# A change to a kernel

A Trainium2 kernel in Tile for eight cores. Each change is traced through the code before it is run; then its result is given, and at the end why.

## The inputs

From the reference program:

~~~python
D_MODEL = 1024
BATCH = 1
SEQ = 256
DEPTH = 1
ATTN_HEADS = 8
HEAD_DIM = 64
ATTN_WIDTH = ATTN_HEADS * HEAD_DIM
CONV_GROUPS = 8
CONV_CH = D_MODEL - ATTN_WIDTH
MIX_WIDTH = ATTN_WIDTH + CONV_CH
IN_COLS = 3 * ATTN_WIDTH + 2 * CONV_CH
CONV_KERNEL = 31
MOBA_BLOCK = 256
MOBA_TOPK = 3
Q_CHUNK = 128
NUM_BUCKETS = 32
MAX_DISTANCE = 128
D_FF = -(-8 * D_MODEL // (3 * 256)) * 256
RMS_EPS = 1e-6
LN_EPS = 1e-5
NEG_INF = -1e30
ATTN_SCALE = HEAD_DIM ** -0.5
kernel_name = 'hymba_moba_conformer_block'
_drawn_inputs = setup_float32
def setup_float32(seed: int = 0) -> dict:
    key = jax.random.key(0)
    ks = jax.random.split(key, 16)
    f32 = jnp.float32
    nrm = lambda k, shape, scale: jax.random.normal(k, shape, f32) * scale
    return {
        'x': jax.random.normal(ks[0], (BATCH, SEQ, D_MODEL), f32),
        'mix_norm_g': 1.0 + nrm(ks[1], (DEPTH, D_MODEL), 0.02),
        'w_in': nrm(ks[2], (DEPTH, D_MODEL, IN_COLS), D_MODEL ** -0.5),
        'rel_bias': nrm(ks[3], (NUM_BUCKETS, ATTN_HEADS), 0.5),
        'conv_w': nrm(ks[4], (DEPTH, CONV_KERNEL, CONV_CH), CONV_KERNEL ** -0.5),
        'conv_b': nrm(ks[5], (DEPTH, CONV_CH), 0.02),
        'conv_ln_g': 1.0 + nrm(ks[6], (DEPTH, CONV_CH), 0.02),
        'conv_ln_b': nrm(ks[7], (DEPTH, CONV_CH), 0.02),
        'w_out': nrm(ks[8], (DEPTH, MIX_WIDTH, D_MODEL), MIX_WIDTH ** -0.5),
        'ffn_norm_g': 1.0 + nrm(ks[9], (DEPTH, D_MODEL), 0.02),
        'w_gate': nrm(ks[10], (DEPTH, D_MODEL, D_FF), D_MODEL ** -0.5),
        'w_up': nrm(ks[11], (DEPTH, D_MODEL, D_FF), D_MODEL ** -0.5),
        'w_down': nrm(ks[12], (DEPTH, D_FF, D_MODEL), D_FF ** -0.5),
        'final_norm_g': 1.0 + nrm(ks[13], (D_MODEL,), 0.02),
    }
def setup_float32(seed=0):
    import zlib
    import numpy as np
    out = dict(_drawn_inputs(seed))
    spreads = {}
    factors = {'mix_norm_g': 4.926,
     'conv_b': 9.284,
     'conv_ln_g': 16.941,
     'conv_ln_b': 17.611,
     'ffn_norm_g': 4.177,
     'final_norm_g': 7.515}
    for name, (base, spread) in spreads.items():
        noise = np.random.default_rng([zlib.crc32(name.encode()), seed]).standard_normal(out[name].shape)
        drawn = base * np.exp(spread * noise) if base else spread * noise
        out[name] = __import__('jax').numpy.asarray(drawn.astype(out[name].dtype))
    for name, factor in factors.items():
        out[name] = (out[name] * factor).astype(out[name].dtype)
    return out
def setup_inputs():
    return {k: jnp.asarray(v).astype(jnp.bfloat16) for k, v in setup_float32(0).items()}
~~~

## The kernel

This version passes the check below. Lines that stand in the diff are not repeated here, as marked.

~~~python
import contextlib
import math
import ml_dtypes
import numpy as np
import concourse.bass as bass
from concourse import mybir
from concourse.kernels.custom_comms.operand import DstId, remote_transfer
from concourse.libnrt import PhysicalAddress, get_dma_mask_from_physical, logical_to_physical_core_id
BF = mybir.dt.bfloat16
F32 = mybir.dt.float32
ACT = mybir.ActivationFunctionType
OP = mybir.AluOpType
AX = mybir.AxisListType
AXES = ("core_a", "core_b", "hbm")
ALL = [list(range(8))]
NEG = -1e30
def input_shard_spec():
    return {
        "rel_bias": (None, AXES),
        "conv_w": (None, None, AXES),
        "conv_b": (None, AXES),
        "conv_ln_g": (None, AXES),
        "conv_ln_b": (None, AXES),
        "w_out": (None, None, AXES),
        "ffn_norm_g": (None, AXES),
        "w_gate": (None, None, AXES),
        "w_up": (None, None, AXES),
        "w_down": (None, AXES, None),
    }
def _bucket(d):
    if d < 16:
        return d
    v = 16 + int(np.float32(np.log(np.float32(d) / np.float32(16))) / np.float32(math.log(8.0)) * np.float32(16))
# ... lines 34 to 55 stand in the diff
            tc.add_manual_dep(inst.ins, e.ins.name,
                              mybir.DependencyInfo(mybir.DependencyClass.Sync, mybir.DependencyReason.DATA),
                              reason="load pacing")
    with tc.sbuf_pool(name="sb", bufs=1) as sb, tc.psum_pool(name="pp", bufs=7) as pp, \
            tc.psum_pool(name="pd", bufs=1) as pdm, \
            nc.allow_non_contiguous_dma(reason="small vectors and head slices"):
        def T(name, shape, dt=F32):
            return sb.tile(shape, dt, name=name)
# ... lines 64 to 87 stand in the diff
            nc.sync.dma_start(out=xt[:, 1], in_=ins["x"][0, 128:256, :])
# ... lines 89 to 157 stand in the diff
                    i2[:].unsqueeze(1).to_broadcast([128, hi - lo, 64]),
                    wt[:, lo:hi].unsqueeze(2).to_broadcast([128, hi - lo, 64]),
                    OP.mult,
                )
            def xpose(i, lo, n):
                ps = P("ps_xT", BF)
                for k in range(n):
                    nc.tensor.transpose(ps[:, 128 * k:128 * k + 128], xt[:, i, 128 * (lo + k):128 * (lo + k) + 128], ident)
                return ps
            def evict(i, lo, n, ps):
                nc.vector.tensor_tensor(
                    xT[:, lo:lo + n, 128 * i:128 * i + 128],
                    ps[:, 0:128 * n].rearrange("p (k t) -> p k t", k=n),
                    g1[:, lo:lo + n].unsqueeze(2).to_broadcast([128, n, 128]),
                    OP.mult,
# ... lines 173 to 230 stand in the diff
            def gather(name, src, **pat):
                cc.remote_dma_broadcast_einops(coll_tiles[name][:], src, remote_sem=sem[name], **pat)
            def to_rank0(name, src):
                for arm in tc.SwitchCoreId([mybir.EngineType.Pool], n=256):
                    rank = arm.logical % 8
                    dst = logical_to_physical_core_id(arm.logical - rank, arm.node_id_4 & 1, trn_type="TRN2")
                    pa = PhysicalAddress.from_phys(dst)
                    mask = get_dma_mask_from_physical(arm.pa.phys, dst)
                    free = [e for e in range(16) if mask >> e & 1]
                    per = len(free) // 8
                    cc.remote_dma_fused([
                        remote_transfer(
                            dst_ids=[DstId(rid=pa.rid, pnc=pa.pnc)],
                            dma_engine_mask=sum(1 << e for e in free[per * j:per * j + per]),
                            remote_sem=sem[name].sem,
                            src=src[16 * j:16 * j + 16, :],
                            dst=coll_tiles[name][16 * rank:16 * rank + 16, 128 * j:128 * j + 128],
                        ) for j in range(8)])
                    if rank == 0:
                        total = 0
                        for q in range(8):
                            sp = logical_to_physical_core_id(arm.logical + q, arm.node_id_4 & 1, trn_type="TRN2")
                            total += bin(get_dma_mask_from_physical(sp, dst)).count("1") // 8 * 8
                        cc.wait_inc(sem[name], total, acquire=[coll_tiles[name][:]])
# ... lines 255 to 368 stand in the diff
                                     start=True, stop=True)
                nc.scalar.copy(pT[i][:, 0:128 * (i + 1)], ps[:, 0:128 * (i + 1)])
            def collect(i):
                ps = P("ps_o")
# ... lines 373 to 489 stand in the diff
                    pd_in = T("pd_in%d%d" % (i, c), [128, 512], BF)
                    for e in range(2):
                        lo = 512 * c + 256 * e
                        ps = P("ps_d")
                        for m in range(3):
                            nc.tensor.matmul(ps[:, 0:256], lhsT=aT[0:kk[m], m, tok], rhs=wd[0:kk[m], m, lo:lo + 256],
                                             start=(m == 0), stop=(m == 2))
                        if e == 0:
                            nc.vector.tensor_scalar(pd_in[:, 0:256], ps[:, 0:256], r2[:, i:i + 1], None, OP.mult)
                        else:
                            nc.scalar.activation(pd_in[:, 256:512], ps[:, 0:256], ACT.Copy, scale=r2[:, i:i + 1])
                    gather("pd%d%d" % (i, c), pd_in[:], rearrange="R (S p) f -> S (R p) f")
            def final(i):
                hr = arrive("hr%d" % i)
                ps = P("ps_f")
                nc.tensor.matmul(ps[:, 0:128], lhsT=hr[:].rearrange("f s p -> f (s p)"), rhs=ident, start=True, stop=False)
                for c in range(2):
                    pd = arrive("pd%d%d" % (i, c))
                    for j in range(4):
# ... lines 509 to 539 stand in the diff
            for i in range(2):
                nc.sync.dma_start(out=out[0, 128 * i:128 * i + 128, :], in_=coll_tiles["o%d" % i][:])
~~~

## The check

Each version is built for the chip and then run in the instruction-level simulator with its race detector on. The run must end, and the outputs must be finite and agree with the reference within bounds. A version can fail by a data race, a semaphore race, a deadlock, NaN or inf, wrong values, a read of memory that it has not written, or a refusal by the build. The simulator fills memory that was never written with NaN and refuses most reads of bytes that still belong to an earlier tile. Tile gives a tile its slot at its first write; tiles of one tag take their slots in the order in which the code first writes them, while other ready work may be reordered; a deadlock over slots is found when the kernel is built. The race detector takes semaphore waits and drains, with what follows from them, as order. Queue order serves between TensorE's matmuls and transposes, except in the row-tile case below; on another engine it does not order a compute instruction's write after an earlier compute instruction's read, whatever the distance. It also counts as data races, when nothing orders them, two engines on one PSUM bank and 32-partition quadrant, reads included; two matmuls from different row tiles of one tiling mode into one bank and quadrant; and two Pool instructions in which different Q7 cores both read or both write the same 16 partitions, the cores being counted from each operand's start partition. A wait on an engine's compute instruction covers its earlier compute instructions. Most reads of SBUF or PSUM bytes last written under another tensor's name are refused, padding included.

## Change 1, to the kernel above

~~~diff
--- before.py
+++ after.py
@@ -34,22 +34,20 @@
     return min(v, 31)
 def _consts():
     p = np.arange(128)
-    a = np.zeros((128, 16), np.float32)
-    a[p, p % 16] = 1.0
-    b = np.zeros((128, 128), np.float32)
-    b[p, 127 - p] = 1.0
-    oh = np.zeros((32, 384), np.float32)
+    a = np.zeros((128, 144), np.float32)
+    a[p, 127 - p] = 1.0
+    a[p, 128 + p % 16] = 1.0
+    oh = np.zeros((32, 256), np.float32)
     for j in range(256):
         oh[_bucket(255 - j), j] = 1.0
-    return [t.astype(ml_dtypes.bfloat16) for t in (a, b, oh)]
+    return [t.astype(ml_dtypes.bfloat16) for t in (a, oh)]
 def kernel(tc, ins, outs):
     nc = tc.nc
     out = outs[0]
     pid = nc.sync.partition_id()
     pid_act = nc.scalar.partition_id()
-    ca_np, cb_np, oh_np = _consts()
+    ca_np, oh_np = _consts()
     ca_d = nc.inline_tensor(ca_np, name="const_a")
-    cb_d = nc.inline_tensor(cb_np, name="const_b")
     oh_d = nc.inline_tensor(oh_np, name="const_oh")
     def after(inst, *events):
         for e in events:
@@ -64,24 +62,18 @@
         def P(name, dt=F32):
             return pp.tile([128, 512 if dt == F32 else 1024], dt, name=name, tag="ps")
         coll_tiles = {}
-        coll_tiles["st"] = T("st_all", [128, 8, 12])
         for i in range(2):
+            coll_tiles["st%d" % i] = T("st_all%d" % i, [128, 8, 6])
             coll_tiles["mx%d" % i] = T("mx_all%d" % i, [128, 8, 128], BF)
             coll_tiles["hg%d" % i] = T("hg_all%d" % i, [128, 8, 128], BF)
+            coll_tiles["ss%d" % i] = T("ss_all%d" % i, [128, 8, 1])
             coll_tiles["hr%d" % i] = T("hr_all%d" % i, [128, 8, 16], BF)
-            coll_tiles["ss%d" % i] = T("ss_all%d" % i, [128, 8, 1])
             for c in range(2):
                 coll_tiles["pd%d%d" % (i, c)] = T("pd_all%d%d" % (i, c), [128, 512], BF)
             coll_tiles["o%d" % i] = T("o_all%d" % i, [128, 1024], BF)
         names = list(coll_tiles)
         with tc.manual_schedule(), contextlib.ExitStack() as stack:
             nc.scalar.preload_act_table(ACT.Exp)
-            dmy = T("dmy", [128, 512], BF)
-            nc.vector.memset(dmy[:], 0.0)
-            dps = pdm.tile([128, 512], F32, name="dps")
-            def warm(n, cols=512):
-                for _ in range(n):
-                    nc.tensor.matmul(dps[:, 0:cols], lhsT=dmy[:, 0:128], rhs=dmy[:, 0:cols], start=True, stop=True)
             xt = T("xt", [128, 2, 1024], BF)
             for h in range(2):
                 nc.sync.dma_start(out=xt[:, 0, 512 * h:512 * h + 512], in_=ins["x"][0, 0:128, 512 * h:512 * h + 512])
@@ -89,69 +81,74 @@
             g1row = T("g1row", [8, 128], BF)
             nc.gpsimd.dma_start(out=g1row[:], in_=ins["mix_norm_g"][0].rearrange("(k p) -> k p", p=128))
             wtmp = T("wtmp", [32, 64], BF)
+            nc.gpsimd.dma_start(out=wtmp[0:31], in_=ins["conv_w"][0])
             w_ag = T("w_ag", [128, 2, 8, 64], BF)
             w_qk = T("w_qk", [128, 8, 2, 64], BF)
             w_v = T("w_v", [128, 8, 64], BF)
             wv5 = ins["w_in"][0].rearrange("(k p) (g h c) -> p k g h c", p=128, g=5, h=8)
             def wslice(g, pid=pid):
                 return wv5[:, :, g, bass.ds(pid, 1), :].rearrange("p k h c -> p k (h c)")
-            ident_f = T("ident_f", [128, 128])
-            nc.gpsimd.memset(ident_f[:], 0.0)
-            nc.gpsimd.affine_select(out=ident_f[:], in_=ident_f[:], compare_op=OP.not_equal, fill=1.0,
+            identp = T("identp", [128, 384], BF)
+            nc.vector.memset(identp[:], 0.0)
+            dmy = T("dmy", [128, 512], BF)
+            nc.vector.memset(dmy[:], 0.0)
+            dps = pdm.tile([128, 512], F32, name="dps")
+            def warm(n, cols=512):
+                for _ in range(n):
+                    nc.tensor.matmul(dps[:, 0:cols], lhsT=dmy[:, 0:128], rhs=dmy[:, 0:cols], start=True, stop=True)
+            ident = identp[:, 128:256]
+            nc.gpsimd.affine_select(out=ident, in_=ident, compare_op=OP.not_equal, fill=1.0,
                                     base=0, pattern=[[-1, 128]], channel_multiplier=1)
-            nc.gpsimd.dma_start(out=wtmp[0:31], in_=ins["conv_w"][0])
-            anti = T("anti", [32, 2, 32], BF)
+            anti = T("anti", [32, 32], BF)
             nc.gpsimd.memset(anti[:], 0.0)
-            for a in range(2):
-                nc.gpsimd.affine_select(out=anti[:, a], in_=anti[:, a], compare_op=OP.not_equal, fill=1.0,
-                                        base=-30 - a, pattern=[[1, 32]], channel_multiplier=1)
-            mhalf = T("mhalf", [128, 4])
+            nc.gpsimd.affine_select(out=anti[:], in_=anti[:], compare_op=OP.not_equal, fill=1.0,
+                                    base=-30, pattern=[[1, 32]], channel_multiplier=1)
+            mhalf = T("mhalf", [128, 1])
             nc.gpsimd.memset(mhalf[:], -0.5)
-            nc.gpsimd.memset(coll_tiles["o1"][:], 0.0)
             vrow = T("vrow", [1, 320], BF)
             nc.scalar.dma_start(out=w_ag[:, 1], in_=wslice(4, pid_act))
             nc.scalar.dma_start(out=w_ag[:, 0], in_=wslice(3, pid_act))
+            nc.scalar.dma_start(out=w_qk[:, :, 0], in_=wslice(0, pid_act))
             rel = T("rel", [32, 1], BF)
             nc.sync.dma_start(out=rel[:], in_=ins["rel_bias"][:, :])
-            oh = T("oh", [32, 384], BF)
+            oh = T("oh", [32, 256], BF)
             nc.sync.dma_start(out=oh[:], in_=oh_d[:, :])
             nc.sync.dma_start(out=vrow[:, 0:64], in_=ins["conv_b"][0:1, :])
-            nc.sync.dma_start(out=w_qk[:, :, 0], in_=wslice(0))
             nc.sync.dma_start(out=w_qk[:, :, 1], in_=wslice(1))
+            nc.sync.dma_start(out=w_v[:], in_=wslice(2))
             nc.sync.dma_start(out=vrow[:, 64:128], in_=ins["conv_ln_g"][0:1, :])
             nc.sync.dma_start(out=vrow[:, 128:192], in_=ins["conv_ln_b"][0:1, :])
-            nc.sync.dma_start(out=w_v[:], in_=wslice(2))
-            cb = T("cb", [128, 128], BF)
-            nc.sync.dma_start(out=cb[:], in_=cb_d[:, :])
-            nc.sync.dma_start(out=vrow[:, 192:320], in_=ins["ffn_norm_g"][0:1, :])
-            ident_t = T("ident", [128, 128], BF)
-            ident = ident_t[:]
-            nc.vector.tensor_copy(ident, ident_f[:])
-            i2 = T("i2", [128, 64], BF)
-            for a in range(2):
-                nc.vector.tensor_copy(i2[64 * a:64 * a + 64, :], ident_f[64 * a:64 * a + 64, 64 * a:64 * a + 64])
-            U = T("U", [128, 144], BF)
-            nc.vector.memset(U[:, 0:16], 0.0)
-            eps = T("eps", [128, 1])
-            nc.vector.memset(eps[:], 1e-6)
-            ones_f = T("ones_f", [128, 1])
-            nc.vector.memset(ones_f[:], 1.0)
+            cst = T("cst", [128, 144], BF)
+            nc.sync.dma_start(out=cst[:], in_=ca_d[:, :])
+            cb, e16 = cst[:, 0:128], cst[:, 128:144]
+            for i in range(2):
+                nc.vector.memset(coll_tiles["o%d" % i][:], 0.0)
+            U = T("U", [128, 288], BF)
+            nc.vector.memset(U[:, 0:32], 0.0)
+            ones_c = T("ones_c", [128, 1], BF)
+            nc.vector.memset(ones_c[:], 1.0)
             ones_r = T("ones_r", [1, 128], BF)
             nc.vector.memset(ones_r[:], 1.0)
             half_r = T("half_r", [1, 128], BF)
             nc.vector.memset(half_r[:], 0.5)
+            eps = T("eps", [128, 1])
+            nc.vector.memset(eps[:], 1e-6)
             erow = T("erow", [1, 384], BF)
-            nc.vector.memset(erow[:], NEG)
-            nc.vector.memset(coll_tiles["o0"][:], 0.0)
-            warm(5)
+            nc.vector.memset(erow[:, 256:384], NEG)
+            i2 = T("i2", [128, 64], BF)
+            for a in range(2):
+                nc.vector.tensor_copy(i2[64 * a:64 * a + 64, :], ident[64 * a:64 * a + 64, 64 * a:64 * a + 64])
+            ident_h = T("ident_h", [128, 128], BF)
+            nc.vector.tensor_scalar(ident_h[:], ident, 0.5, None, OP.mult)
+            warm(4)
             g1 = T("g1", [128, 8])
             ssx = T("ssx", [128, 2])
             junk = T("junk", [128, 1024], BF)
             xT = T("xT", [128, 8, 256], BF)
             r = T("r", [128, 2])
             re = T("re", [128, 2])
-            wdiag = T("wdiag", [128, 32, 64], BF)
-            wt = T("wt", [128, 32], BF)
+            wdiag = T("wdiag", [128, 16, 64], BF)
+            wt = T("wt", [128, 16], BF)
             def diag(eng, lo, hi):
                 eng.tensor_tensor(
                     wdiag[:, lo:hi, :],
@@ -173,58 +170,28 @@
                 )
             def rstd1(i):
                 nc.gpsimd.tensor_scalar(re[:, i:i + 1], ssx[:, i:i + 1], 4e-6, None, OP.add)
-                nc.gpsimd.tensor_tensor(r[:, i:i + 1], re[:, i:i + 1], mhalf[:, 0:1], OP.pow)
+                nc.gpsimd.tensor_tensor(r[:, i:i + 1], re[:, i:i + 1], mhalf[:], OP.pow)
             for i in range(2):
                 nc.scalar.activation(junk[:], xt[:, i], ACT.Square, scale=1.0 / 16, accum_out=ssx[:, i:i + 1])
+            x0a = xpose(0, 0, 4)
             ps = P("ps_g1", BF)
             nc.tensor.transpose(ps[:, 0:8], g1row[:], ident[0:8, 0:8])
             nc.vector.tensor_copy(g1[:], ps[:, 0:8])
-            x0a = xpose(0, 0, 4)
+            x0b = xpose(0, 4, 4)
+            evict(0, 0, 4, x0a)
+            evict(0, 4, 4, x0b)
             ps_w = P("ps_wt")
             for a in range(2):
-                nc.tensor.matmul(ps_w[64 * a:64 * a + 64, 0:32], lhsT=wtmp[0:31, :], rhs=anti[0:31, a],
-                                 start=True, stop=True)
-            x0b = xpose(0, 4, 4)
-            evict(0, 0, 4, x0a)
-            nc.vector.tensor_copy(wt[:], ps_w[:, 0:32])
+                nc.tensor.matmul(ps_w[64 * a:64 * a + 64, 0:16], lhsT=wtmp[0:31, :],
+                                 rhs=anti[0:31].rearrange("j (s h) -> j h s", h=2)[:, a], start=True, stop=True)
+            nc.vector.tensor_copy(wt[:], ps_w[:, 0:16])
             rstd1(0)
-            diag(nc.gpsimd, 4, 7)
-            evict(0, 4, 4, x0b)
+            diag(nc.gpsimd, 0, 8)
+            rstd1(1)
+            diag(nc.gpsimd, 8, 16)
             x1a = xpose(1, 0, 4)
-            x1c = xpose(1, 6, 2)
-            x1b = xpose(1, 4, 2)
-            for k in range(2):
-                nc.scalar.activation(xT[:, 6 + k, 128:256], x1c[:, 128 * k:128 * k + 128], ACT.Copy, scale=g1[:, 6 + k:7 + k])
+            x1b = xpose(1, 4, 4)
             evict(1, 0, 4, x1a)
-            evict(1, 4, 2, x1b)
-            rstd1(1)
-            diag(nc.vector, 0, 4)
-            diag(nc.gpsimd, 7, 20)
-            diag(nc.gpsimd, 20, 32)
-            ps_rel = P("ps_rel")
-            nc.tensor.matmul(ps_rel[0:1, 0:384], lhsT=rel[:], rhs=oh[:], start=True, stop=True)
-            nc.scalar.copy(erow[:, 0:256], ps_rel[0:1, 0:256])
-            bias = T("bias", [128, 256], BF)
-            esrc = erow[:]
-            esrc = bass.AP(esrc.tensor, esrc.offset, [list(esrc.ap[0]), [1, 128], [1, 256]])
-            nc.sync.dma_start(out=bias[:], in_=esrc)
-            wo = T("wo", [128, 8, 128], BF)
-            for b in range(2):
-                nc.sync.dma_start(out=wo[64 * b:64 * b + 64], in_=ins["w_out"][0, 512 * b:512 * b + 512, :].rearrange(
-                    "(r p) n -> p r n", p=64))
-            xres = T("xres", [128, 2, 128], BF)
-            nc.sync.dma_start(out=xres[:], in_=ins["x"][0].rearrange("(i p) (s n) -> p i s n", p=128, s=8)[
-                :, :, bass.ds(pid, 1), :].rearrange("p i s n -> p i (s n)"))
-            e16_t = T("e16", [128, 16], BF)
-            nc.sync.dma_start(out=e16_t[:], in_=ca_d[:, :])
-            e16 = e16_t[:]
-            wg = T("wg", [128, 8, 352], BF)
-            wu = T("wu", [128, 8, 352], BF)
-            def load_gu(t, n, q):
-                return nc.sync.dma_start(out=t[:, 2 * q:2 * q + 2],
-                                         in_=ins[n][0, 256 * q:256 * q + 256, :].rearrange("(r p) n -> p r n", p=128))
-            gu = [(wg, "w_gate", q) for q in range(4)] + [(wu, "w_up", q) for q in range(4)]
-            load_gu(*gu[0])
             cc = stack.enter_context(tc.collective(
                 replica_groups=ALL, shared_outs=[t[:] for t in coll_tiles.values()], sems=len(names)))
             sem = dict(zip(names, cc.sems))
@@ -255,114 +222,91 @@
             def arrive(name):
                 cc.wait_inc(sem[name], 16, acquire=[coll_tiles[name][:]])
                 return coll_tiles[name]
-            pu_ps = P("ps_uT")
-            pgs, pas = [], []
-            for i in range(2):
-                for g, lst in ((1, pgs), (0, pas)):
+            def glu_mm(i):
+                lst = []
+                for g in (1, 0):
                     ps = P("ps_glu")
                     for k in range(8):
                         nc.tensor.matmul(ps[:, 0:64], lhsT=xT[:, k, 128 * i:128 * i + 128], rhs=w_ag[:, g, k],
                                          start=(k == 0), stop=(k == 7))
                     lst.append(ps)
+                return lst
             uu = []
-            for i in range(2):
+            def glu_act(i, pg, pa):
                 th = T("th%d" % i, [128, 64])
-                nc.scalar.activation(th[:], pgs[i][:, 0:64], ACT.Tanh, scale=r[:, i:i + 1])
+                nc.scalar.activation(th[:], pg[:, 0:64], ACT.Tanh, scale=r[:, i:i + 1])
                 ar = T("ar%d" % i, [128, 64])
-                nc.vector.tensor_scalar(ar[:], pas[i][:, 0:64], r[:, i:i + 1], None, OP.mult)
+                nc.vector.tensor_scalar(ar[:], pa[:, 0:64], r[:, i:i + 1], None, OP.mult)
                 u = T("u%d" % i, [128, 64], BF)
                 nc.vector.scalar_tensor_tensor(u[:], th[:], 1.0, ar[:], OP.add, OP.mult)
                 uu.append(u)
-            ps_R = P("ps_R")
-            for i in range(2):
-                nc.tensor.matmul(ps_R[:, 128 * i:128 * i + 128], lhsT=r[:, i:i + 1].to_broadcast([128, 128]),
-                                 rhs=ident_f[:], start=True, stop=True)
-            R = T("R", [128, 256])
-            nc.scalar.copy(R[:], ps_R[:, 0:256])
-            ps_qk = P("ps_qk")
-            def proj_qk(lo, hi):
-                for k in range(lo, hi):
-                    nc.tensor.matmul(ps_qk[:, 0:256], lhsT=w_qk[:, k].rearrange("p a b -> p (a b)"),
-                                     rhs=xT[:, k, :], start=(k == 0), stop=(k == 7))
-            proj_qk(0, 4)
-            for i in range(2):
-                for par in range(2):
-                    nc.tensor.matmul(pu_ps[64 * par:64 * par + 64, 64 * i:64 * i + 64], lhsT=uu[i][:],
-                                     rhs=ident.rearrange("p (m h) -> p h m", h=2)[:, par], start=True, stop=True)
-            nc.vector.tensor_copy(U[:, 16:144], pu_ps[:, 0:128])
-            proj_qk(4, 8)
-            ps_y = P("ps_y")
-            nc.tensor.matmul(ps_y[:, 0:128], lhsT=ones_r[:], rhs=vrow[:, 0:64].unsqueeze(1).to_broadcast([1, 2, 64]),
-                             start=True, stop=False)
-            for s in range(16):
-                nc.tensor.matmul(ps_y[:, 0:128], lhsT=U[:, 16 - s:144 - s],
-                                 rhs=wdiag[:, 2 * s:2 * s + 2, :].rearrange("p a b -> p (a b)"),
-                                 start=False, stop=(s == 15))
+            def u_transpose(i):
+                ps = P("ps_uT")
+                nc.tensor.matmul(ps[0:64, 0:128], lhsT=uu[i][:], rhs=ident, start=True, stop=True)
+                nc.tensor.matmul(ps[64:128, 0:128], lhsT=uu[i][:], rhs=identp[:, 127:255], start=True, stop=(i == 0))
+                if i == 1:
+                    nc.tensor.matmul(ps[64:128, 0:128], lhsT=uu[0][:], rhs=identp[:, 255:383], start=False, stop=True)
+                nc.vector.tensor_copy(U[:, 32 + 128 * i:160 + 128 * i], ps[:, 0:128])
+            ps_y, ygh, st_ev = [], [], []
+            def conv(i):
+                ps = P("ps_y")
+                nc.tensor.matmul(ps[:, 0:64], lhsT=ones_r[:], rhs=vrow[:, 0:64], start=True, stop=False)
+                for s in range(16):
+                    lo = 32 + 128 * i - 2 * s
+                    nc.tensor.matmul(ps[:, 0:64], lhsT=U[:, lo:lo + 128], rhs=wdiag[:, s], start=False, stop=(s == 15))
+                ps_y.append(ps)
+                st_in = T("st_in%d" % i, [128, 6])
+                st_ev.append(nc.vector.bn_stats(st_in[:], ps[:, 0:64]))
+                gather("st%d" % i, st_in[:], repeat="R p f -> S p R f")
+                y = T("ygh%d" % i, [128, 64])
+                nc.vector.tensor_tensor(y[:], ps[:, 0:64], gh, OP.mult)
+                ygh.append(y)
+            qk = [T("qk%d" % i, [128, 128], BF) for i in range(2)]
+            v = T("v", [128, 2, 64], BF)
             qT = T("qT", [64, 256], BF)
             kT = T("kT", [64, 256], BF)
-            nc.vector.tensor_tensor(kT[:], ps_qk[64:128, 0:256], R[64:128, :], OP.mult)
-            nc.vector.scalar_tensor_tensor(qT[:], ps_qk[0:64, 0:256], 0.5, R[0:64, :], OP.mult, OP.mult)
-            st_in = T("st_in", [128, 12])
-            for h in range(2):
-                st_ev = nc.vector.bn_stats(st_in[:, 6 * h:6 * h + 6], ps_y[:, 64 * h:64 * h + 64])
-            gather("st", st_in[:], repeat="R p f -> S p R f")
-            pr = [T("pr%d" % i, [128, 256], BF) for i in range(2)]
-            sm = [T("sm%d" % i, [128, 2]) for i in range(2)]
-            dg = [T("dg%d" % i, [128, 128], BF) for i in range(2)]
-            nmax = [T("nmax%d" % i, [128, 1]) for i in range(2)]
-            ps_v3 = P("ps_v3")
-            for q in range(2):
-                nc.tensor.matmul(ps_v3[:, 128 * q:128 * q + 128], lhsT=half_r[:],
-                                 rhs=vrow[:, 64 + 64 * q:128 + 64 * q].unsqueeze(1).to_broadcast([1, 2, 64]),
-                                 start=True, stop=True)
-            v3 = T("v3", [128, 256])
-            nc.scalar.copy(v3[:], ps_v3[:, 0:256])
-            gh, bh = v3[:, 0:128], v3[:, 128:256]
-            scores = []
-            for i in range(2):
-                nk = 128 * (i + 1)
-                ps = P("ps_s")
-                nc.tensor.matmul(ps[:, 0:nk], lhsT=qT[:, 128 * i:128 * i + 128], rhs=kT[:, 0:nk],
-                                 start=True, stop=False)
-                nc.tensor.matmul(ps[:, 0:nk], lhsT=cb[:], rhs=bias[:, 256 - nk:256], start=False, stop=True)
-                scores.append(ps)
-            ygh = T("ygh", [128, 128])
-            nc.vector.tensor_tensor(ygh[:], ps_y[:, 0:128], gh, OP.mult)
-            def soften(i):
-                nk = 128 * (i + 1)
-                nc.vector.tensor_reduce(nmax[i][:], scores[i][:, 0:nk], AX.X, OP.max, negate=True)
-                nc.scalar.activation(pr[i][:, 0:nk], scores[i][:, 0:nk], ACT.Exp, bias=nmax[i][:],
-                                     accum_out=sm[i][:, 0:1])
-            soften(0)
-            ps_g2 = P("ps_g2")
-            nc.tensor.matmul(ps_g2[:, 0:1], lhsT=vrow[:, 192:320], rhs=ones_r[:, 0:1], start=True, stop=True)
-            v = T("v", [128, 2, 64], BF)
-            for i in range(2):
+            def qk_proj(i):
+                ps = P("ps_qk")
+                for k in range(8):
+                    nc.tensor.matmul(ps[:, 0:128], lhsT=xT[:, k, 128 * i:128 * i + 128],
+                                     rhs=w_qk[:, k].rearrange("p a b -> p (a b)"), start=(k == 0), stop=(k == 7))
+                nc.scalar.activation(qk[i][:], ps[:, 0:128], ACT.Copy, scale=r[:, i:i + 1])
+            def v_proj(i):
                 ps = P("ps_v")
                 for k in range(8):
                     nc.tensor.matmul(ps[:, 0:64], lhsT=xT[:, k, 128 * i:128 * i + 128], rhs=w_v[:, k],
                                      start=(k == 0), stop=(k == 7))
                 nc.scalar.activation(v[:, i], ps[:, 0:64], ACT.Copy, scale=r[:, i:i + 1])
-            g2 = T("g2", [128, 1])
-            nc.scalar.copy(g2[:], ps_g2[:, 0:1])
-            st = arrive("st")
-            mv = T("mv", [128, 2, 2])
-            for h in range(2):
-                nc.vector.bn_aggr(mv[:, :, h], st[:, :, 6 * h:6 * h + 6])
-            rs = T("rs", [128, 2])
-            nc.vector.tensor_scalar(rs[:], mv[:, 1], 1e-5, None, OP.add)
-            nc.gpsimd.tensor_tensor(rs[:], rs[:], mhalf[:, 0:2], OP.pow)
-            soften(1)
-            zz = T("zz", [128, 128])
-            for h in range(2):
-                c = slice(64 * h, 64 * h + 64)
-                nc.vector.scalar_tensor_tensor(zz[:, c], gh[:, c], mv[:, 0, h:h + 1], ygh[:, c], OP.mult, OP.subtract)
-            mx_in = T("mx_in", [128, 256], BF)
+            def qk_transpose(i):
+                ps = P("ps_qkT")
+                tok = slice(128 * i, 128 * i + 128)
+                nc.tensor.matmul(ps[0:64, 0:128], lhsT=qk[i][:, 0:64], rhs=ident_h[:], start=True, stop=True)
+                nc.tensor.matmul(ps[0:64, 128:256], lhsT=qk[i][:, 64:128], rhs=ident, start=True, stop=True)
+                nc.vector.tensor_copy(qT[:, tok], ps[0:64, 0:128])
+                nc.vector.tensor_copy(kT[:, tok], ps[0:64, 128:256])
+            pr = [T("pr%d" % i, [128, 256], BF) for i in range(2)]
+            sm = [T("sm%d" % i, [128, 2]) for i in range(2)]
+            dg = [T("dg%d" % i, [128, 128], BF) for i in range(2)]
+            nmax = [T("nmax%d" % i, [128, 1]) for i in range(2)]
             pT = [T("pT%d" % i, [128, 256], BF) for i in range(2)]
-            tz = T("tz", [128, 128])
-            def attend(i):
+            mx_in = [T("mx_in%d" % i, [128, 128], BF) for i in range(2)]
+            bias = T("bias", [128, 256], BF)
+            def score(i):
+                nk = 128 * (i + 1)
+                ps = P("ps_s")
+                nc.tensor.matmul(ps[:, 0:nk], lhsT=qT[:, 128 * i:128 * i + 128], rhs=kT[:, 0:nk],
+                                 start=True, stop=False)
+                nc.tensor.matmul(ps[:, 0:nk], lhsT=cb, rhs=bias[:, 256 - nk:256], start=False, stop=True)
+                return ps
+            def soften(i, ps):
+                nk = 128 * (i + 1)
+                nc.vector.tensor_reduce(nmax[i][:], ps[:, 0:nk], AX.X, OP.max, negate=True)
+                nc.scalar.activation(pr[i][:, 0:nk], ps[:, 0:nk], ACT.Exp, bias=nmax[i][:],
+                                     accum_out=sm[i][:, 0:1])
+            def scale_p(i):
                 nc.vector.reciprocal(sm[i][:, 1:2], sm[i][:, 0:1])
                 nc.vector.tensor_scalar(dg[i][:], ident, sm[i][:, 1:2], 2.0, OP.mult, OP.mult)
+            def attend(i):
                 ps = P("ps_pT")
                 for j in range(i + 1):
                     nc.tensor.matmul(ps[:, 128 * j:128 * j + 128], lhsT=pr[i][:, 128 * j:128 * j + 128], rhs=dg[i][:],
@@ -373,117 +317,153 @@
                 for j in range(i + 1):
                     nc.tensor.matmul(ps[0:64, 0:128], lhsT=v[:, j], rhs=pT[i][:, 128 * j:128 * j + 128],
                                      start=(j == 0), stop=(j == i))
-                nc.scalar.copy(mx_in[0:64, 128 * i:128 * i + 128], ps[0:64, 0:128])
+                nc.scalar.copy(mx_in[i][0:64, :], ps[0:64, 0:128])
+            mv = [T("mv%d" % i, [128, 2]) for i in range(2)]
+            rs = [T("rs%d" % i, [128, 2]) for i in range(2)]
+            zz = [T("zz%d" % i, [128, 64]) for i in range(2)]
+            tz = [T("tz%d" % i, [128, 64]) for i in range(2)]
+            mx_ev = []
+            def ln_a(i):
+                st = arrive("st%d" % i)
+                nc.vector.bn_aggr(mv[i][:], st[:])
+                nc.vector.tensor_scalar(rs[i][:, 0:1], mv[i][:, 1:2], 1e-5, None, OP.add)
+                nc.gpsimd.tensor_tensor(rs[i][:, 1:2], rs[i][:, 0:1], mhalf[:], OP.pow)
+                nc.vector.scalar_tensor_tensor(zz[i][:], gh, mv[i][:, 0:1], ygh[i][:], OP.mult, OP.subtract)
+            def ln_b(i):
+                nc.vector.scalar_tensor_tensor(zz[i][:], zz[i][:], rs[i][:, 1:2], bh, OP.mult, OP.subtract)
+                nc.scalar.activation(tz[i][:], zz[i][:], ACT.Tanh, scale=-1.0)
+                su = T("su%d" % i, [128, 64], BF)
+                nc.vector.scalar_tensor_tensor(su[:], tz[i][:], 1.0, zz[i][:], OP.add, OP.mult)
+                ps = P("ps_su")
+                nc.tensor.matmul(ps[64:128, 0:128], lhsT=su[:], rhs=ident, start=True, stop=True)
+                mx_ev.append(nc.vector.tensor_scalar(mx_in[i][64:128, :], ps[64:128, 0:128], -1.0, None, OP.mult))
+            pg, pa = glu_mm(0)
+            glu_act(0, pg, pa)
+            ps_rel = P("ps_rel")
+            nc.tensor.matmul(ps_rel[0:1, 0:256], lhsT=rel[:], rhs=oh[:], start=True, stop=True)
+            nc.scalar.copy(erow[:, 0:256], ps_rel[0:1, 0:256])
+            esrc = erow[:]
+            esrc = bass.AP(esrc.tensor, esrc.offset, [list(esrc.ap[0]), [1, 128], [1, 256]])
+            nc.sync.dma_start(out=bias[:], in_=esrc)
+            nc.sync.dma_start(out=vrow[:, 192:320], in_=ins["ffn_norm_g"][0:1, :])
+            wo = T("wo", [128, 8, 128], BF)
+            for b in range(2):
+                nc.sync.dma_start(out=wo[64 * b:64 * b + 64], in_=ins["w_out"][0, 512 * b:512 * b + 512, :].rearrange(
+                    "(r p) n -> p r n", p=64))
+            xres = T("xres", [128, 2, 128], BF)
+            nc.sync.dma_start(out=xres[:], in_=ins["x"][0].rearrange("(i p) (s n) -> p i s n", p=128, s=8)[
+                :, :, bass.ds(pid, 1), :].rearrange("p i s n -> p i (s n)"))
+            u_transpose(0)
+            evict(1, 4, 4, x1b)
+            ps_v3 = P("ps_v3")
+            v3 = T("v3", [128, 128])
+            gh, bh = v3[:, 0:64], v3[:, 64:128]
+            conv(0)
+            nc.tensor.matmul(ps_v3[:, 0:128], lhsT=half_r[:], rhs=vrow[:, 64:192], start=True, stop=True)
+            nc.scalar.copy(v3[:], ps_v3[:, 0:128])
+            qk_proj(0)
+            pg, pa = glu_mm(1)
+            glu_act(1, pg, pa)
+            qk_transpose(0)
+            v_proj(0)
+            ln_a(0)
+            u_transpose(1)
+            s0 = score(0)
+            soften(0, s0)
+            conv(1)
+            ln_b(0)
+            scale_p(0)
+            qk_proj(1)
             attend(0)
-            for h in range(2):
-                c = slice(64 * h, 64 * h + 64)
-                nc.vector.scalar_tensor_tensor(zz[:, c], zz[:, c], rs[:, h:h + 1], bh[:, c], OP.mult, OP.subtract)
-            nc.scalar.activation(tz[:], zz[:], ACT.Tanh, scale=-1.0)
             collect(0)
+            gather("mx0", mx_in[0][:], repeat="R p f -> S p R f")
+            ln_a(1)
+            qk_transpose(1)
+            v_proj(1)
+            s1 = score(1)
+            soften(1, s1)
+            scale_p(1)
+            ln_b(1)
             attend(1)
-            su = T("su", [128, 128], BF)
-            nc.vector.scalar_tensor_tensor(su[:], tz[:], 1.0, zz[:], OP.add, OP.mult)
-            ps = P("ps_su")
-            for h in range(2):
-                nc.tensor.matmul(ps[64:128, 128 * h:128 * h + 128], lhsT=su[:, 64 * h:64 * h + 64], rhs=ident,
-                                 start=True, stop=True)
-            mx_ev = []
-            for i in range(2):
-                mx_ev.append(nc.vector.tensor_scalar(
-                    mx_in[64:128, 128 * i:128 * i + 128].rearrange("p (m h) -> p m h", h=2),
-                    ps[64:128, 0:256].rearrange("p (h m) -> p m h", h=2)[:, 64 * i:64 * i + 64], -1.0, None, OP.mult))
             collect(1)
-            nc.scalar.preload_act_table(ACT.Silu)
-            warm(2)
-            for n, a in enumerate(gu):
-                if n == 0:
-                    continue
-                d = load_gu(*a)
-                if n == 1:
-                    after(d, st_ev)
+            gather("mx1", mx_in[1][:], repeat="R p f -> S p R f")
+            ps_g2 = P("ps_g2")
+            nc.tensor.matmul(ps_g2[:, 0:1], lhsT=vrow[:, 192:320], rhs=ones_r[:, 0:1], start=True, stop=True)
+            g2 = T("g2", [128, 1])
+            nc.scalar.copy(g2[:], ps_g2[:, 0:1])
+            wg = T("wg", [128, 8, 352], BF)
+            wu = T("wu", [128, 8, 352], BF)
             wd = T("wd", [128, 3, 1024], BF)
+            def load_gu(t, n, q):
+                return nc.sync.dma_start(out=t[:, 2 * q:2 * q + 2],
+                                         in_=ins[n][0, 256 * q:256 * q + 256, :].rearrange("(r p) n -> p r n", p=128))
+            for q in range(4):
+                d = load_gu(wg, "w_gate", q)
+                if q == 0:
+                    after(d, st_ev[0])
+            for q in range(4):
+                d = load_gu(wu, "w_up", q)
+                if q == 0:
+                    after(d, mx_ev[0])
             wd_l = [nc.sync.dma_start(out=wd[:, 0], in_=ins["w_down"][0, 0:128, :])]
-            after(wd_l[0], mx_ev[1])
             wd_l.append(nc.sync.dma_start(out=wd[:, 1], in_=ins["w_down"][0, 128:256, :]))
             wd_l.append(nc.sync.dma_start(out=wd[0:96, 2], in_=ins["w_down"][0, 256:352, :]))
             g3 = T("g3", [128, 128], BF)
             nc.sync.dma_start(out=g3[:], in_=ins["final_norm_g"].rearrange("(j n) -> j n", j=8).unsqueeze(1).to_broadcast(
                 [8, 16, 128]))
-            R2 = T("R2", [128, 2, 128])
             r2 = T("r2", [128, 2])
-            for i in range(2):
-                gather("mx%d" % i, mx_in[:, 128 * i:128 * i + 128], repeat="R p f -> S p R f")
-            bones = T("bones", [128, 128])
+            bones = T("bones", [128, 128], BF)
             sel = T("sel", [128, 8, 128], BF)
-            nc.gpsimd.memset(sel[:], 0.0)
-            sel_d = sel[:]
-            sel_d = bass.AP(sel_d.tensor, sel_d.offset, [list(sel_d.ap[0]), [144, 8], [1, 16]])
-            nc.gpsimd.tensor_copy(sel_d, e16.unsqueeze(1).to_broadcast([128, 8, 16]))
-            nc.gpsimd.tensor_copy(bones[:].rearrange("p (j q) -> p j q", j=8), e16.unsqueeze(1).to_broadcast([128, 8, 16]))
-            hsq = []
-            for i in range(2):
+            hbs = []
+            def out_proj(i):
                 mx = arrive("mx%d" % i)
                 ps = P("ps_h")
                 nc.tensor.matmul(ps[:, 0:128], lhsT=xres[:, i], rhs=ident, start=True, stop=False)
                 for q in range(8):
                     nc.tensor.matmul(ps[:, 0:128], lhsT=wo[:, q], rhs=mx[:, q], start=False, stop=(q == 7))
                 hg_in = T("hg_in%d" % i, [128, 128], BF)
-                hg_ev = nc.vector.tensor_scalar(hg_in[:], ps[:, 0:128], g2[:], None, OP.mult)
-                sq = T("hsq%d" % i, [128, 128])
+                nc.vector.tensor_scalar(hg_in[:], ps[:, 0:128], g2[:], None, OP.mult)
+                gather("hg%d" % i, hg_in[:], repeat="R p f -> S p R f")
+                sq = T("hsq%d" % i, [128, 128], BF)
                 nc.scalar.activation(sq[:], ps[:, 0:128], ACT.Square, scale=1.0 / 32)
-                hsq.append(sq)
                 hb = T("hb%d" % i, [128, 128], BF)
                 nc.scalar.copy(hb[:], ps[:, 0:128])
-                gather("hg%d" % i, hg_in[:], repeat="R p f -> S p R f")
-                if i == 1:
-                    warm(2)
-                    after(wd_l[1], hg_ev)
-                    for t in range(2):
-                        ps = P("ps_ss")
-                        nc.tensor.matmul(ps[:, 0:1], lhsT=hsq[t][:], rhs=ones_f[:], start=True, stop=True)
-                        ss_in = T("ss_in%d" % t, [128, 1])
-                        nc.vector.tensor_scalar(ss_in[:], ps[:, 0:1], 1e-6 / 8, None, OP.add)
-                        gather("ss%d" % t, ss_in[:], repeat="R p f -> S p R f")
-                        hr_in = hbs + [hb]
-                        gather("hr%d" % t, hr_in[t][:].rearrange("p (s f) -> p s f", s=8), rearrange="R p S f -> S p R f")
-                else:
-                    hbs = [hb]
+                hbs.append(hb)
+                return sq
+            def ss_send(i, sq):
+                ps = P("ps_ss")
+                nc.tensor.matmul(ps[:, 0:1], lhsT=sq[:], rhs=ones_c[:], start=True, stop=True)
+                ss_in = T("ss_in%d" % i, [128, 1])
+                nc.vector.tensor_scalar(ss_in[:], ps[:, 0:1], 1e-6 / 8, None, OP.add)
+                gather("ss%d" % i, ss_in[:], repeat="R p f -> S p R f")
             def rstd2(i):
                 ssa = arrive("ss%d" % i)
                 q = r2[:, i:i + 1]
                 nc.vector.tensor_reduce(q, ssa[:].rearrange("p r o -> p (r o)"), AX.X, OP.add)
-                nc.gpsimd.tensor_tensor(q, q, mhalf[:, 0:1], OP.pow)
-            def bcast2(i):
-                ps = P("ps_R2")
-                nc.tensor.matmul(ps[:, 0:128], lhsT=r2[:, i:i + 1].to_broadcast([128, 128]), rhs=ident_f[:],
-                                 start=True, stop=True)
-                nc.vector.tensor_copy(R2[:, i], ps[:, 0:128])
+                nc.gpsimd.tensor_tensor(q, q, mhalf[:], OP.pow)
             kk = [128, 128, 96]
             aT = T("aT", [128, 3, 256], BF)
+            sg = [T("sg%d" % i, [128, 352]) for i in range(2)]
+            aa = [T("aa%d" % i, [128, 352], BF) for i in range(2)]
             def project(w, hg):
-                lst = []
+                ps = P("ps_gu")
+                for k in range(8):
+                    nc.tensor.matmul(ps[:, 0:352], lhsT=hg[:, k], rhs=w[:, k], start=(k == 0), stop=(k == 7))
+                return ps
+            def gate(i, pu):
+                for m in range(3):
+                    c = slice(128 * m, 128 * m + kk[m])
+                    nc.vector.tensor_tensor(aa[i][:, c], sg[i][:, c], pu[:, c], OP.mult)
+            def gate_transpose(i):
                 for m in range(3):
                     n = kk[m]
-                    ps = P("ps_gu")
-                    for k in range(8):
-                        nc.tensor.matmul(ps[0:n, 0:128], lhsT=w[:, k, 128 * m:128 * m + n], rhs=hg[:, k],
-                                         start=(k == 0), stop=(k == 7))
-                    lst.append(ps)
-                return lst
-            def silu(i, pgs):
-                sgs = []
-                for m in range(3):
-                    n = kk[m]
-                    gs = T("gs%d%d" % (i, m), [128, 128])
-                    nc.vector.tensor_tensor(gs[0:n], pgs[m][0:n, 0:128], R2[0:n, i], OP.mult)
-                    sg = T("sg%d%d" % (i, m), [128, 128])
-                    nc.scalar.activation(sg[0:n], gs[0:n], ACT.Silu)
-                    sgs.append(sg)
-                return sgs
-            def gate(i, sgs, pus):
-                for m in range(3):
-                    n = kk[m]
-                    nc.vector.tensor_tensor(aT[0:n, m, 128 * i:128 * i + 128], sgs[m][0:n], pus[m][0:n, 0:128], OP.mult)
+                    ps = P("ps_aT")
+                    nc.tensor.matmul(ps[0:n, 0:128], lhsT=aa[i][:, 128 * m:128 * m + n], rhs=ident, start=True, stop=True)
+                    dst = aT[0:n, m, 128 * i:128 * i + 128]
+                    if m == 1:
+                        nc.vector.tensor_copy(dst, ps[0:n, 0:128])
+                    else:
+                        nc.scalar.copy(dst, ps[0:n, 0:128])
             def down(i):
                 tok = slice(128 * i, 128 * i + 128)
                 for c in range(2):
@@ -509,31 +489,46 @@
                         nc.tensor.matmul(ps[:, 0:128], lhsT=sel[:, 4 * c + j], rhs=pd[:, 128 * j:128 * j + 128],
                                          start=False, stop=(c == 1 and j == 3))
                 sq = T("sq%d" % i, [128, 128])
-                sso = T("sso%d" % i, [128, 2])
-                nc.scalar.activation(sq[:], ps[:, 0:128], ACT.Square, scale=1.0 / 32, accum_out=sso[:, 0:1])
+                sso = T("sso%d" % i, [128, 1], BF)
+                with nc.allow_low_precision(reason="one bf16 rounding per block of a positive sum"):
+                    nc.scalar.activation(sq[:], ps[:, 0:128], ACT.Square, scale=1.0 / 32, accum_out=sso[:])
                 ps2 = P("ps_so2")
-                nc.tensor.matmul(ps2[:, 0:1], lhsT=bones[:], rhs=sso[:, 0:1], start=True, stop=True)
-                nc.scalar.activation(sso[:, 1:2], ps2[:, 0:1], ACT.Ln, bias=eps[:])
-                nc.scalar.activation(sso[:, 1:2], sso[:, 1:2], ACT.Exp, scale=-0.5)
+                nc.tensor.matmul(ps2[:, 0:1], lhsT=bones[:], rhs=sso[:], start=True, stop=True)
+                sd = T("sd%d" % i, [128, 2])
+                nc.scalar.activation(sd[:, 0:1], ps2[:, 0:1], ACT.Sqrt, bias=eps[:])
+                nc.vector.reciprocal(sd[:, 1:2], sd[:, 0:1])
                 o_in = T("o_in%d" % i, [128, 128], BF)
-                nc.vector.scalar_tensor_tensor(o_in[:], ps[:, 0:128], sso[:, 1:2], g3[:], OP.mult, OP.mult)
+                nc.vector.scalar_tensor_tensor(o_in[:], ps[:, 0:128], sd[:, 1:2], g3[:], OP.mult, OP.mult)
                 to_rank0("o%d" % i, o_in)
-            hg = [arrive("hg0"), None]
-            pg0 = project(wg, hg[0])
+            sq0 = out_proj(0)
+            ss_send(0, sq0)
+            nc.scalar.preload_act_table(ACT.Silu)
+            sq1 = out_proj(1)
+            after(wd_l[0], mx_ev[1])
+            hg0 = arrive("hg0")
+            pg0 = project(wg, hg0)
             rstd2(0)
+            nc.scalar.activation(sg[0][:], pg0[:, 0:352], ACT.Silu, scale=r2[:, 0:1])
+            ss_send(1, sq1)
+            for i in range(2):
+                gather("hr%d" % i, hbs[i][:].rearrange("p (s f) -> p s f", s=8), rearrange="R p S f -> S p R f")
+            nc.vector.memset(sel[:], 0.0)
+            sel_d = sel[:]
+            sel_d = bass.AP(sel_d.tensor, sel_d.offset, [list(sel_d.ap[0]), [144, 8], [1, 16]])
+            nc.vector.tensor_copy(sel_d, e16.unsqueeze(1).to_broadcast([128, 8, 16]))
+            nc.vector.tensor_copy(bones[:].rearrange("p (j q) -> p j q", j=8), e16.unsqueeze(1).to_broadcast([128, 8, 16]))
+            pu0 = project(wu, hg0)
+            gate(0, pu0)
+            hg1 = arrive("hg1")
             rstd2(1)
-            bcast2(0)
-            sg0 = silu(0, pg0)
-            pu0 = project(wu, hg[0])
-            gate(0, sg0, pu0)
-            hg[1] = arrive("hg1")
-            pg1 = project(wg, hg[1])
-            bcast2(1)
-            sg1 = silu(1, pg1)
-            nc.scalar.preload_act_table(ACT.Ln)
+            pg1 = project(wg, hg1)
+            nc.scalar.activation(sg[1][:], pg1[:, 0:352], ACT.Silu, scale=r2[:, 1:2])
+            gate_transpose(0)
+            pu1 = project(wu, hg1)
+            nc.scalar.preload_act_table(ACT.Sqrt)
+            gate(1, pu1)
             down(0)
-            pu1 = project(wu, hg[1])
-            gate(1, sg1, pu1)
+            gate_transpose(1)
             down(1)
             final(0)
             final(1)
~~~

### Trace

1. Hunks, in order.
   - `_consts`: `a` becomes [128,144] (reversal plus e16), `b` goes, `oh` shrinks to 256 columns.
   - Collective tiles: `st` splits into `st0`/`st1` of [128,8,6]; 16 names instead of 15, so 16 semaphores.
   - Setup: `identp` [128,384] bf16 replaces `ident_f`; `anti` [32,32]; `mhalf` [128,1]; `U` [128,288]; `wdiag` 16 taps; both `o` memsets on VectorE; `ones_c`, `ident_h` are new.
   - Front: `xpose(1,4,4)` is one tile; its eviction comes later.
   - Middle: functions `glu_mm`, `u_transpose`, `conv`, `qk_proj`, `qk_transpose`, `ln_a`, `ln_b` take half-sequences; tag `ps` order changes; `v3` is [128,128].
   - FFN: `project` puts tokens on partitions, `gate_transpose` is new, `r2` is applied as `scale`.
   - Final: `sso` bf16, Sqrt plus reciprocal for Ln/Exp; the tail calls are reordered.

2. Constants. `a[p, 127 - p]` sits in columns 0:128 and `128 + p % 16` in 128:144; `cb, e16 = cst[:, 0:128], cst[:, 128:144]` matches, and the DMA of `cst` writes all 144 columns. `oh` has 256 columns, and `ps_rel[0:1, 0:256]` and `erow[:, 0:256]` use 256. Columns 256:384 of `erow` come from the NEG memset. The bias pattern reaches 127+255=382, inside 384.

3. Identity. `identp` is zeroed on VectorE, then `affine_select` on GpSimd puts ones at p=m in columns 128:256, giving identp[p,128+p]=1. Is the shifted slice right? `identp[:, 127:255]` at column m has its one at p=m-1, so output m holds u[m-1], and m=0 gives zero. `identp[:, 255:383]` has a one only at m=0, p=127, which is the last token of the first half. The shift is right for both halves. A bf16 operand at column 127 starts at a multiple of 2 bytes, which is the alignment the Trainium skill (SBUF) asks for.

4. Does the third matmul of `u_transpose(1)` add? The `start=True` matmul on partitions 64:128 sets the bits on its 128 columns, and `start=False` then adds. The top matmul uses quadrants 0 and 1, so its `start` does not clear the bits below. This closes by the zero-region rule of the Trainium skill (PSUM): bank × quadrants written.

5. Convolution taps. `anti` has a one at j+col=30. With `"j (s h) -> j h s"` and `[:, a]`, col=2s+a, so wt[64a+c, s]=w[30-2s-a]. U holds u[t] on top and u[t-1] below. For i=0: s=0 gives lo=32, s=8 gives lo=16, s=15 gives lo=2, reading columns 2:130; columns 0:32 are zeroed and 32:160 are written by `u_transpose(0)`. For i=1, s=0 reads 160:288 and s=15 reads 130:258. Tap 31 (s=15, a=1) has j=-1, so its weight is zero. The arithmetic holds.

6. `conv(i)` also has a VectorE tail: `nc.vector.tensor_tensor(y[:], ps[:, 0:64], gh, OP.mult)`. Who writes `gh`? The call site reads, in order:
   - `ps_v3 = P("ps_v3")`
   - `v3 = T("v3", [128, 128])`
   - `gh, bh = v3[:, 0:64], v3[:, 64:128]`
   - `conv(0)`
   - `nc.tensor.matmul(ps_v3[:, 0:128], ...)`
   - `nc.scalar.copy(v3[:], ps_v3[:, 0:128])`

   The names are bound, so Python raises nothing when `conv(0)` runs. The only write of `v3` is the ScalarE copy after `conv(0)`.

7. Could the scheduler put the copy first? Dependencies come from the access order of the code: the read of `v3` is traced before any write, so the relation found is write-after-read, which holds the copy behind the multiply rather than before it. The block is also under `tc.manual_schedule()`. Could another line fill `v3` earlier? `T` only names a tile with `sb.tile`; no memset, copy or DMA names `v3`, and a write under another tile's name would not count. In the earlier code `nc.scalar.copy(v3[:], ps_v3[:, 0:256])` stood above `nc.vector.tensor_tensor(ygh[:], ps_y[:, 0:128], gh, OP.mult)`; the move of the multiply into `conv` reversed that order for the first half.

8. The consequence: for i=0 the multiply reads 64 fp32 columns on 128 partitions that nothing has written. `v3` has not even had the first write that gives it a slot. If the simulator lets the read through, `ygh0` is NaN, and it flows into `zz[0]`, `su0` and `mx_in0`. `conv(1)` comes after the copy and reads valid bytes.

9. Slots of tag `ps`, seven buffers. First writes run x0a, g1, x0b, wt, x1a, x1b, pg, pa, rel, uT, y0, v3, qk0, and so on. `x1b`, the sixth, is read by `evict(1, 4, 4, x1b)` after `u_transpose(0)`; in between come pg, pa, rel and uT, each of which has an earlier freed slot. `ps_y` of one half is last read inside `conv` itself. No cycle appears that would come before the read of step 6.

10. LayerNorm shapes: `bn_stats` on 64 columns writes 6, gathered to [128,8,6], and `bn_aggr` takes that to [128,2]. `ln_b` negates twice: zz = rs·(gh·mean − y·gh) − bh, then −1.0 in `mx_ev`. The scheme is consistent.

11. FFN: `project` gives tokens by 352 columns, 1408 bytes, within one 2 KiB bank. `gate` covers 128, 128 and 96 columns, and `gate_transpose` writes `aT[0:n]`. `sel` and `bones` are written on VectorE before `final`. The bf16 accumulator `sso` stands under `allow_low_precision`, and both matmul operands there are bf16.

12. Weighing. The other rewritten parts hold in the lines traced. The fault of step 6 lies on every schedule: `conv(0)` multiplies by `gh` before the sole write of `v3`. NaN in the outputs would be its later effect; the read itself comes first. The forecast is a failure by a read of memory never written.

Verdict before the run: it reads memory that it has not written, or goes out of bounds (chance of passing: 4 in 100).

### Result

The version read memory that it had not written, or went out of bounds.

~~~text
concourse.bass_interp.WorkerFailure: Worker process crashed during simulation: 1 (exit code 1), 2 (exit code 1), 3 (exit code 1), 4 (exit code 1), 5 (exit code 1), 6 (exit code 1), 7 (exit code 1), 8 (exit code 1)
Worker 1 raised RuntimeError: Attempt to read data for sbuf tensor v3_305 (id: 83) accessed memory that's uninitialized
(The other workers' errors are in this exception's `raised`, and on stderr.)
~~~

## Trying a fix

Step 6 already found this fault. The message names `v3_305`, the [128, 128] tile behind `gh`; `conv(0)` multiplies by it before its only write. The repair can put the `ps_v3` matmul and the copy ahead of that call, since both halves read `gh` inside `conv`.

~~~diff
--- before.py
+++ after.py
@@ -359,7 +359,7 @@
             v3 = T("v3", [128, 128])
             gh, bh = v3[:, 0:64], v3[:, 64:128]
-            conv(0)
             nc.tensor.matmul(ps_v3[:, 0:128], lhsT=half_r[:], rhs=vrow[:, 64:192], start=True, stop=True)
             nc.scalar.copy(v3[:], ps_v3[:, 0:128])
+            conv(0)
             qk_proj(0)
             pg, pa = glu_mm(1)
~~~

The copy now fills all 128 columns of `v3` before either `conv` reads `gh`. Its inputs, `half_r` and `vrow[:, 64:192]`, are written earlier in the code. In tag `ps` only the first writes of `ps_v3` and the first `ps_y` change places; the bank is read at once by the copy, so seven slots still suffice. No tile grows. The remaining risk is a second fault in the large rewrite, hidden because the run stopped in the first half. Chance of passing: 85 in 100.

The patched version passed the check.

The run confirms that placing the pair above `conv(0)` cures the fault and that no second failure was hidden in the check; the patched version was not run on a chip. No hunk was tested alone.

## Why change 1 failed

The deciding rule is that memory must be written before it is read, which the stated check gives. A read traced before its tile's only write gets no wait on that write. Before the change the copy stood above the multiply, so the multiply waited for it. A chip would be harmed too: whatever bytes lie in `v3` would multiply the first half's convolution output in `ygh0`, though `ln_a(0)` reads the right `gh` after the copy (not run).

The trace in hindsight. Steps 6 and 7 decided it. Step 9 is loose on one point: `pg` is the seventh first write of seven buffers, so it can take the unused buffer and needs no freed one. Its order of first writes describes the failing version; in the patched version `ps_v3` is first written before the first `ps_y`, while `ps_y` is still last read inside `conv`. The recounts hold: taps read columns 2:130 for s=15, the bias reaches 382, and 352 fp32 columns take 1408 bytes. The result settles step 8's condition: the simulator refused the read, so no NaN travelled on. The slot order after qk0 in step 9 was not worked through by hand, but both versions reached the simulator, so neither build found a deadlock over slots. The pass also bears out step 12's view that the other rewritten parts hold together, under this check.

To carry over. When straight-line code is folded into helper functions and reordered, check at each call site that every tile the helper reads through an outer name has been written above the call, or in the helper above the read, not merely bound.
